# A change to a kernel

A Trainium2 kernel in raw Bass. Each change is traced through the code before it is run; then its result is given, and at the end why.

## The inputs

From the reference program:

~~~python
D_MODEL = 1024
BATCH = 1
SEQ = 512
DEPTH = 1
N_META = 16
SB_BLOCK = 128
PAD = SB_BLOCK - N_META
SB_HEADS = 8
SB_HEAD_DIM = 64
SB_WIDTH = SB_HEADS * SB_HEAD_DIM
DN_HEADS = 8
DN_HEAD_DIM = 64
DN_WIDTH = DN_HEADS * DN_HEAD_DIM
DN_CONV = 4
DN_CHUNK = 64
PEER_HEADS = 8
PEER_N_KEYS = 128
PEER_N_EXPERTS = PEER_N_KEYS * PEER_N_KEYS
PEER_QUERY_DIM = 256
PEER_HALF = PEER_QUERY_DIM // 2
PEER_TOPK = 16
PEER_TOKEN_BLOCK = 256
EPS = 1e-6
IN_SPLITS = [SB_WIDTH, SB_WIDTH, SB_WIDTH, 3 * DN_WIDTH, DN_WIDTH, DN_HEADS, DN_HEADS, D_MODEL, D_MODEL]
IN_COLS = sum(IN_SPLITS)
kernel_name = "hybrid_stickbreak_gdn_peer_block"
_drawn_inputs = setup_inputs
def setup_inputs(seed: int = 0) -> dict:
    key = jax.random.key(seed)
    ks = jax.random.split(key, 20)
    f32 = jnp.float32
    def nrm(k, shape, s):
        return jax.random.normal(k, shape, f32) * s
    dt = jnp.exp(jax.random.uniform(ks[8], (DEPTH, DN_HEADS), f32, np.log(1e-3), np.log(1e-1)))
    return {
        "x": nrm(ks[0], (BATCH, SEQ, D_MODEL), 1.0),
        "meta_tokens": nrm(ks[1], (N_META, D_MODEL), 1.0),
        "norm1_g": 1.0 + nrm(ks[2], (DEPTH, D_MODEL), 0.02),
        "w_in": nrm(ks[3], (DEPTH, D_MODEL, IN_COLS), D_MODEL ** -0.5),
        "sb_q_norm_g": 1.0 + nrm(ks[4], (DEPTH, SB_HEAD_DIM), 0.02),
        "sb_k_norm_g": 1.0 + nrm(ks[5], (DEPTH, SB_HEAD_DIM), 0.02),
        "dn_conv_w": nrm(ks[6], (DEPTH, DN_CONV, 3 * DN_WIDTH), DN_CONV ** -0.5),
        "dn_a_log": jnp.log(jax.random.uniform(ks[7], (DEPTH, DN_HEADS), f32, 1.0, 16.0)),
        "dn_dt_bias": dt + jnp.log(-jnp.expm1(-dt)),
        "dn_out_norm_g": 1.0 + nrm(ks[9], (DEPTH, DN_HEAD_DIM), 0.02),
        "w_sb_out": nrm(ks[10], (DEPTH, SB_WIDTH, D_MODEL), SB_WIDTH ** -0.5),
        "w_dn_out": nrm(ks[11], (DEPTH, DN_WIDTH, D_MODEL), DN_WIDTH ** -0.5),
        "w_o": nrm(ks[12], (DEPTH, D_MODEL, D_MODEL), D_MODEL ** -0.5),
        "norm2_g": 1.0 + nrm(ks[13], (DEPTH, D_MODEL), 0.02),
        "peer_w_q": nrm(ks[14], (DEPTH, D_MODEL, PEER_HEADS * PEER_QUERY_DIM), D_MODEL ** -0.5),
        "peer_sub_keys": nrm(ks[15], (DEPTH, 2, PEER_N_KEYS, PEER_HALF), PEER_HALF ** -0.5),
        "peer_u": nrm(ks[16], (DEPTH, PEER_N_EXPERTS, D_MODEL), D_MODEL ** -0.5),
        "peer_v": nrm(ks[17], (DEPTH, PEER_N_EXPERTS, D_MODEL), 0.5),
    }
def setup_inputs(seed=0):
    import zlib
    import numpy as np
    out = dict(_drawn_inputs(seed))
    spreads = {}
    factors = {'sb_q_norm_g': 4.344, 'sb_k_norm_g': 4.16, 'dn_out_norm_g': 2.833}
    for name, (base, spread) in spreads.items():
        noise = np.random.default_rng([zlib.crc32(name.encode()), seed]).standard_normal(out[name].shape)
        drawn = base * np.exp(spread * noise) if base else spread * noise
        out[name] = __import__('jax').numpy.asarray(drawn.astype(out[name].dtype))
    for name, factor in factors.items():
        out[name] = (out[name] * factor).astype(out[name].dtype)
    return out
~~~

## The kernel

This version passes the check below. Parts that the changes do not touch are left out, as marked.

~~~python
import math
from contextlib import ExitStack
import concourse.bass as bass
from concourse import mybir
ALU = mybir.AluOpType
ACT = mybir.ActivationFunctionType
F32 = mybir.dt.float32
F32R = mybir.dt.float32r
F16 = mybir.dt.float16
U32 = mybir.dt.uint32
AX_X = mybir.AxisListType.X
P = 128
D = 1024
DC = D // P
META = 16
SEQ = 512
TOK = META + SEQ
NT = SEQ // P
HEADS = 8
HD = 64
PAIRS = HEADS // 2
EPS = 1e-6
RING = 4
KEYS = 128
TOPK = 16
HK = HEADS * TOPK
# ... lines 27 to 114 left out
def input_projections(nc, c, xT, w_v, w_full, w_xonly, w_ba, gains, gates_dram):
    with ExitStack() as own:
        sb = lambda name, shape, dt=F32: c["sb"](own, name, shape, dt)
        sem = lambda name: own.enter_context(nc.semaphore(name))
# ... lines 119 to 200 left out
        def _(dve):
# ... lines 202 to 209 left out
            nc.vector.tensor_tensor(ba_l[:, :, :], ba_w[:, :, :], ba_h[:, :, :].bitcast(F32),
                                    ALU.subtract).then_inc(ba_split, 1)
            for k in range(DC):
                dve.wait_ge(x_hi, k + 1)
                nc.vector.tensor_tensor(xl[:, k, :], x[:, k, :], xh[:, k, :].bitcast(F32),
                                        ALU.subtract).then_inc(x_lo, 1)
            def lo(slot, his):
                dve.wait_ge(st.hi, his)
                nc.vector.tensor_tensor(ring_l[:, slot, :, :], ring[:, slot, :, :],
                                        ring_h[:, slot, :, :].bitcast(F32), ALU.subtract).then_inc(st.lo, 1)
# ... lines 220 to 302 left out
def token_scalars(nc, c):
    with ExitStack() as own:
        sb = lambda name, shape: c["sb"](own, name, shape, F32)
        sem = lambda name: own.enter_context(nc.semaphore(name))
        shape = [P, NT + 1, HEADS]
        y, soft, decay = sb("dt_shifted", shape), sb("dt_soft", shape), sb("decay_rate", [P, HEADS])
# ... lines 309 to 311 left out
        beta_done, rate_done, shifted = sem("beta_done"), sem("rate_done"), sem("shifted")
# ... lines 313 to 318 left out
        def _(act):
# ... lines 320 to 322 left out
            act.wait_ge(shifted, 1)
# ... lines 324 to 330 left out
        def _(dve):
# ... lines 332 to 334 left out
            nc.vector.scalar_tensor_tensor(out=soft[:, :, :], in0=y[:, :, :], scalar=-1.0, in1=y[:, :, :],
                                           op0=ALU.mult, op1=ALU.max).then_inc(shifted, 1)
# ... lines 337 to 344 left out
            sums = ps[:, 0, 0:40].rearrange("p (n h) -> p n h", h=HEADS)
            totals = ps[:, 1, 0:40].rearrange("p (n h) -> p n h", h=HEADS)
            turn(nc.vector.tensor_copy(G, sums))
            turn.then(nc.vector.tensor_copy(last, totals))
            turn.then(nc.vector.tensor_tensor(tail, last, G, ALU.subtract))
# ... lines 350 to 375 left out
def head_pairs(nc, c):
    with ExitStack() as own:
        sb = lambda name, shape, dt=F32: c["sb"](own, name, shape, dt)
        sem = lambda name: own.enter_context(nc.semaphore(name))
# ... lines 380 to 418 left out
        S = {name: sem(name) for name in names}
# ... lines 420 to 456 left out
        def _(pool):
            with pool.Fori(0, PAIRS) as i:
# ... lines 459 to 483 left out
                def level(l):
                    for n in range(NT + 1):
                        if (l, n) not in LEVEL_TILES:
                            continue
# ... lines 488 to 490 left out
                        if l >= 3:
                            wait("y_ready", STEP_TILES.index((l - 2, n)) + 1)
# ... lines 493 to 498 left out
                for unit, a in UNITS:
                    if unit == "level" and a + 1 < LEVELS:
                        level(a + 1)
                    if unit == "soft" and ATT[a][1] > 0:
                        e, kb = ATT[a]
                        q0 = first_query(kb)
                        d = DIAG.index((e, kb))
# ... lines 506 to 522 left out
        def _(act):
            with act.Fori(0, PAIRS) as i:
# ... lines 525 to 564 left out
                for unit, a in UNITS:
                    if unit == "level":
                        for n in range(NT + 1):
                            if (a, n) not in STEP_TILES:
                                continue
                            t, r = STEP_TILES.index((a, n)), tile_rows(n)
# ... lines 571 to 605 left out
        def _(dve):
            with dve.Fori(0, PAIRS) as i:
# ... lines 608 to 620 left out
                for j in range(3, -1, -1):
                    for w in range(3):
                        raw, s = row(proj, i + (w + 1) * PAIRS), 3 - j
                        tap = cwp[:, w, j:j + 1]
                        if s == 0:
                            turn(nc.vector.tensor_scalar(conv[:, w, :], raw, tap, None, ALU.mult))
                            continue
                        dve.wait_ge(dve_steps, i * 9 + (s - 1) * 3 + w + 1)
                        last = nc.vector.scalar_tensor_tensor(out=conv[:, w, s:], in0=raw[:, 0:TOK - s], scalar=tap,
# ... lines 630 to 639 left out
                def grow_rows(n):
# ... lines 641 to 643 left out
                    for e in range(2):
                        last = nc.vector.tensor_scalar(dt_[0:r, n, e, 0:r], grow[:, e, :], ps_[0:r, 2, n, e:e + 1], 0.0,
                                                       ALU.subtract, ALU.min)
# ... lines 647 to 692 left out
                for n in range(NT + 1):
                    r = tile_rows(n)
                    wait("level_ready", n + 1)
                    inc(nc.vector.tensor_tensor(xx[0:r, n, :, 1, 0:r], both(c["ident"][0:r, 0:r], 2),
                                                ml[0:r, 0, n, :, 0:r], ALU.subtract), "xt_ready")
                for unit, a in UNITS:
                    if unit == "products":
                        for n in range(NT + 1):
                            if (a, n) not in STEP_TILES:
                                continue
                            t, r = STEP_TILES.index((a, n)), tile_rows(n)
# ... lines 704 to 706 left out
                            inc(nc.vector.tensor_tensor(part, part, bank[0:r, 6 + t % 2, 0:4 * r].rearrange(
                                "p (e w c) -> p e w c", e=2, w=2)[:, :, w0:, :], ALU.subtract), "x_updated")
# ... lines 709 to 720 left out
                for n in range(NT):
                    wait("state_product", n + 1)
                    if n == 0:
                        inc(nc.vector.tensor_copy(state[:, 1, :], bank[:, 3, 0:HD]), "state_ready")
                        continue
# ... lines 726 to 740 left out
        def _(pe):
            mm = nc.tensor.matmul
            with pe.Fori(0, PAIRS) as i:
# ... lines 744 to 795 left out
                for unit, a in UNITS:
                    tiles = [n for n in range(NT + 1) if (a, n) in STEP_TILES]
                    if unit == "level":
                        for n in tiles:
                            t, r = STEP_TILES.index((a, n)), tile_rows(n)
                            wait("level_ready", LEVEL_TILES.index((a, n)) + 1, alone=n == 0)
                            if a == 1:
                                wait("x_ready", NT + 1)
                            else:
                                wait("x_updated", STEP_TILES.index((a - 1, n)) + 1)
# ... lines 806 to 811 left out
                    elif unit == "products":
                        for n in tiles:
                            t, r = STEP_TILES.index((a, n)), tile_rows(n)
# ... lines 815 to 835 left out
                    elif unit == "cum":
                        e, kb = ATT[a]
                        r, q0 = tile_rows(kb), first_query(kb)
                        if kb:
                            wait("z_masked", DIAG.index((e, kb)) + 1)
# ... lines 841 to 844 left out
                        if kb < NT:
                            later = q0 + P if kb else 0
                            wait("later_ready", DIAG.index(ATT[a - 1]) + 1)
# ... lines 848 to 898 left out
def mix_and_add(nc, c, w_mixers, w_o, gates_dram, xT):
    with ExitStack() as own:
        sb = lambda name, shape, dt=F32: c["sb"](own, name, shape, dt)
        sem = lambda name: own.enter_context(nc.semaphore(name))
# ... lines 903 to 965 left out
        def _(dve):
            def lo(k):
                dve.wait_ge(st.hi, k + 1)
                nc.vector.tensor_tensor(ring_l[:, k % RING, :, :], ring[:, k % RING, :, :],
                                        ring_h[:, k % RING, :, :].bitcast(F32), ALU.subtract).then_inc(st.lo, 1)
            def mix_low(m):
                dve.wait_ge(mix_hi, m + 1)
                nc.vector.tensor_tensor(ml[:, m, :], parts[:, m % 2, 0, :], mh[:, m, :].bitcast(F32),
                                        ALU.subtract).then_inc(mix_lo, 1)
            for k in range(DC):
                dve.wait_ge(o_hi, k + 1)
                nc.vector.tensor_tensor(ol[:, k, :], mixer_out[:, k, :], oh[:, k, :].bitcast(F32),
                                        ALU.subtract).then_inc(o_lo, 1)
# ... lines 979 to 1020 left out
def peer_scores(nc, c, w_q, keys_dram):
    with ExitStack() as own:
        sb = lambda name, shape, dt=F32: c["sb"](own, name, shape, dt)
        sem = lambda name: own.enter_context(nc.semaphore(name))
# ... lines 1025 to 1036 left out
        n = 2 * HEADS
# ... lines 1038 to 1075 left out
        def _(dve):
# ... lines 1077 to 1082 left out
            for k in range(DC):
                dve.wait_ge(x_hi, k + 1)
                nc.vector.tensor_tensor(xl[:, k, :], work[:, k, :], xh[:, k, :].bitcast(F32),
                                        ALU.subtract).then_inc(x_lo, 1)
            def lo(slot, his):
                dve.wait_ge(st.hi, his)
                nc.vector.tensor_tensor(ring_l[:, slot, :, :], ring[:, slot, :, :],
                                        ring_h[:, slot, :, :].bitcast(F32), ALU.subtract).then_inc(st.lo, 1)
# ... lines 1091 to 1115 left out
            last.then_inc(summed, 1)
            pe.wait_ge(x_lo, DC)
            pe.wait_ge(keys_loaded, 16)
            def project(k, slot):
                pe.wait_ge(st.lo, k + 1)
                for ch in range(DC):
                    last = products(nc, ps[:, 2 + slot % 2, :], (ring_h[:, slot, ch, :], ring_l[:, slot, ch, :]),
                                    (xh[:, ch, :], xl[:, ch, :]), ch == 0, ch == DC - 1)
                last.then_inc(st.used, 1)
            def score(k, slot):
                pe.wait_ge(st.evacuated, k + 1)
                for t in range(NT):
                    last = nc.tensor.matmul(ps[:, 4 + slot % 2, t * P:(t + 1) * P],
                                            query[:, slot % 2, t * P:(t + 1) * P], keys[:, slot % 2, :], start=True,
                                            stop=True)
                last.then_inc(scored, 1)
            for r in range(RING):
                if r >= 2:
                    pe.wait_ge(st.evacuated, r - 1)
                project(r, r)
                if r >= 1:
                    if r >= 3:
                        pe.wait_ge(stored, r - 2)
                    score(r - 1, r - 1)
            with pe.Fori(1, n // RING) as i:
                for r in range(RING):
                    pe.wait_ge(st.evacuated, i * RING + (r - 1))
                    project(i * RING + r, r)
                    pe.wait_ge(stored, i * RING + (r - 2))
                    score(i * RING + (r - 1), (r - 1) % RING)
            pe.wait_ge(stored, n - 2)
            score(n - 1, RING - 1)
GATE_TOKENS = 8
PAIRS_A = 48
PAIRS_B = SEQ // GATE_TOKENS
BLOCK = 64
HALF_ROWS = KEYS * BLOCK
def experts(nc, c, acts_dram, gates_dram, u_dram, v_dram, out):
    R = 4
    N = KEYS
    with ExitStack() as own:
        sb = lambda name, shape, dt=F32: c["sb"](own, name, shape, dt)
        sem = lambda name: own.enter_context(nc.semaphore(name))
        raw = sb("raw", [P, R, D])
        wh, wl = sb("expert_hi", [P, R, D], F32R), sb("expert_lo", [P, R, D], F32R)
        acts = sb("gelu", [P, R, SEQ])
        mh, ml = sb("w_hi", [P, 2, SEQ], F32R), sb("w_lo", [P, 2, SEQ], F32R)
        first, second, high, low16 = (sb(name, [P, 2, GATE_TOKENS, KEYS], F16)
                                      for name in ("first_hot", "second_hot", "second_hi", "second_lo"))
        idx = sb("half_index", [P, HEADS, 2, TOPK], U32)
        pos = sb("top_position", [P, HEADS, TOPK], U32)
        rank = sb("half_rank", [P, 2, HEADS, TOPK], U32)
        total = sb("gate_total", [P, HEADS])
        part16 = sb("gate_part", [P, P], F16)
        rest = sb("gate_rest", [P, SEQ])
        shared = c["shared"]
        scores = c["scores"]
        at = 2 * HEADS * NT * KEYS
        def carve(shape):
            nonlocal at
            size = math.prod(shape)
            names = "abcd"[:len(shape)]
            view = shared[:, at:at + size].rearrange(f"p ({' '.join(names)}) -> p {' '.join(names)}",
                                                     **dict(zip(names, shape)))
            at += size
            return view
        cand = carve([HEADS, TOPK * TOPK])
        match = carve([2, HEADS, TOPK * TOPK])
        val = carve([HEADS, 2, TOPK])
        idxf = carve([HEADS, 2, TOPK])
        top = carve([HEADS, TOPK])
        rankf = carve([2, HEADS, TOPK])
        picked = carve([3, HK])
        whole = shared[:, at:at + P]
        rows = [shared[:, b * HALF_ROWS:(b + 1) * HALF_ROWS].rearrange("p (j t) -> p j t", t=BLOCK) for b in range(2)]
        acts_in = shared[:, 0:R * SEQ].rearrange("p (r t) -> p r t", t=SEQ)
        gates_in = shared[:, R * SEQ:2 * R * SEQ].rearrange("p (r t) -> p r t", t=SEQ)
        h, xh, xl = c["h"], c["x2h"], c["x2l"]
        ps = own.enter_context(nc.psum_tensor("psE", [P, 8, 512], F32))
        loaded = [sem(f"raw_loaded{r}") for r in range(R)]
        acts_stored = [sem(f"acts_stored{r}") for r in range(R)]
        rows_stored = [sem(f"rows_stored{b}") for b in range(2)]
        w_loaded = [sem(f"w_loaded{r}") for r in range(R)]
        names = """hi_done lo_done chunk_used gelu_done route_steps shifted exped picked_ready turned taken hot_ready
            high_ready low_ready gates_made gates_moved weighted w_hi_done w_lo_done y_done y_added out_stored""".split()
        S = {n: sem("e_" + n) for n in names}
        block = own.enter_context(nc.Block())
        @block.sync
        def _(sp):
            def load(s):
                r = s % R
                if s < N:
                    sp.dma_start(raw[:, r, :].rearrange("p (c i) -> p c i", i=P), u_dram[s]).then_inc(loaded[r], 16)
                else:
                    sp.dma_start(raw[:, r, :], v_dram[s - N]).then_inc(loaded[r], 16)
            def store_acts(j):
                sp.wait_ge(S["gelu_done"], j + 1)
                sp.dma_start(acts_dram[j], acts[:, j % R, :]).then_inc(acts_stored[j % R], 16)
            def store_rows(b):
                sp.wait_ge(S["gates_moved"], 2 * (BLOCK // GATE_TOKENS) * (b + 1))
                sp.dma_start(gates_dram[:, :, b * BLOCK:(b + 1) * BLOCK].rearrange("j i t -> i j t"),
                             rows[b % 2]).then_inc(rows_stored[b % 2], 16)
            def load_w(j):
                r = j % R
                if j >= R:
                    sp.wait_ge(S["w_lo_done"], j - R + 1)
                sp.dma_start(acts_in[:, r, :], acts_dram[j]).then_inc(w_loaded[r], 16)
                sp.dma_start(gates_in[:, r, :], gates_dram[j]).then_inc(w_loaded[r], 16)
            for s in range(R):
                load(s)
            per = BLOCK // GATE_TOKENS
            for s in range(N + 3):
                if s < N:
                    sp.wait_ge(S["lo_done"], s + 1)
                    load(s + R)
                if s >= 3:
                    store_acts(s - 3)
                b, rest_of = divmod(s - PAIRS_A - 4, per)
                if 1 <= b <= SEQ // BLOCK and rest_of == 0:
                    store_rows(b - 1)
            for b in range(2):
                sp.wait_ge(rows_stored[b], 16 * (SEQ // BLOCK // 2))
            for r in range(R):
                sp.wait_ge(acts_stored[r], 16 * (N // R))
            for j in range(R):
                load_w(j)
            for s in range(N, 2 * N - R):
                sp.wait_ge(S["lo_done"], s + 1)
                load(s + R)
                load_w(s - N + R)
            for m in range(DC):
                sp.wait_ge(S["y_added"], m + 1)
                sp.dma_start(out[m], h[:, m, :]).then_inc(S["out_stored"], 16)
            sp.wait_ge(S["out_stored"], 16 * DC)
        @block.scalar
        def _(act):
            def hi(s):
                act.wait_ge(loaded[s % R], 16 * (s // R + 1))
                if s >= R:
                    act.wait_ge(S["chunk_used"], s - R + 1)
                nc.scalar.activation(wh[:, s % R, :], raw[:, s % R, :], ACT.Copy).then_inc(S["hi_done"], 1)
            def gelu(j):
                act.wait_ge(S["chunk_used"], j + 1)
                if j >= R:
                    act.wait_ge(acts_stored[j % R], 16 * (j // R))
                nc.scalar.activation(acts[:, j % R, :], ps[:, 6 + j % 2, :], ACT.Gelu).then_inc(S["gelu_done"], 1)
            def exponents(i):
                act.wait_ge(S["shifted"], i + 1)
                nc.scalar.activation(picked[:, 2, :], picked[:, 2, :], ACT.Exp).then_inc(S["exped"], 1)
            def move(p):
                b, n = divmod(p, BLOCK // GATE_TOKENS)
                for g in range(2):
                    act.wait_ge(S["gates_made"], 2 * p + g + 1)
                    if b >= 2 and n == 0 and g == 0:
                        act.wait_ge(rows_stored[b % 2], 16 * (b // 2))
                    t0 = n * GATE_TOKENS + g * 4
                    nc.scalar.activation(rows[b % 2][:, :, t0:t0 + 4].rearrange("p j t -> p t j"),
                                         ps[:, 4 + g, :].rearrange("p (t j) -> p t j", j=KEYS), ACT.Copy,
                                         scale=1.0 / 4096).then_inc(S["gates_moved"], 1)
            def split_w(j):
                act.wait_ge(S["weighted"], j + 1)
                if j >= 2:
                    act.wait_ge(S["chunk_used"], N + j - 1)
                nc.scalar.activation(mh[:, j % 2, :], acts_in[:, j % R, :], ACT.Copy).then_inc(S["w_hi_done"], 1)
            for s in range(N + 3):
                hi(s)
                if s < PAIRS_A and s % 12 == 10:
                    exponents(s // 12)
                if s >= 3:
                    gelu(s - 3)
                    if 0 <= s - 3 - PAIRS_A < PAIRS_B:
                        move(s - 3 - PAIRS_A)
            split_w(0)
            for j in range(N):
                if j + 3 < N:
                    hi(N + j + 3)
                if j + 1 < N:
# ... lines 1293 to 1299 stand in the diff
                nc.gpsimd.tensor_tensor(low16[:, p % 2, :, :], second[:, p % 2, :, :], part,
                                        ALU.mult).then_inc(S["low_ready"], 1)
        @block.vector
        def _(dve):
            v = nc.vector
            def low(s):
# ... lines 1306 to 1329 stand in the diff
            def take(i):
                dve.wait_ge(S["turned"], i + 1)
                tokens = slice(i * P, (i + 1) * P)
                v.tensor_scalar(part16[:, :], ps[:, 2, tokens], 4096.0, None, ALU.mult)
                step(v.tensor_scalar(whole, ps[:, 2, tokens], 4096.0, None, ALU.mult))
                v.tensor_copy(ps[:, 3, tokens], part16[:, :])
# ... lines 1336 to 1349 stand in the diff
                along = lambda ap: ap.rearrange("p h (a b) -> p h a b", b=1).broadcast_to(grid)
                across = lambda ap: ap.rearrange("p h (a b) -> p h a b", a=1).broadcast_to(grid)
                square = lambda ap: ap.rearrange("p h (a b) -> p h a b", b=TOPK)
                v.tensor_copy(idxf, idx[:, :, :, :])
# ... lines 1354 to 1361 stand in the diff
                v.tensor_tensor(gate, top, top[:, :, 0:1].broadcast_to([P, HEADS, TOPK]),
                                ALU.subtract).then_inc(S["shifted"], 1)
                dve.wait_ge(S["shifted"], i + 1)
                step(v.tensor_copy(rankf, rank[:, :, :, :]))
                ranks = c["iotaf"][:, :].rearrange("p (h a b) -> p h a b", h=1, a=1).broadcast_to(grid)
# ... lines 1367 to 1382 stand in the diff
                v.tensor_tensor(gate, gate, total[:, :].rearrange("p (h a) -> p h a", a=1).broadcast_to([P, HEADS, TOPK]),
                                ALU.mult).then_inc(S["picked_ready"], 1)
                dve.wait_ge(S["picked_ready"], i + 1)
            def one_hot(p):
                if p >= 2:
                    dve.wait_ge(S["gates_made"], 2 * (p - 1))
                tokens = slice(p * GATE_TOKENS, (p + 1) * GATE_TOKENS)
                grid = [P, GATE_TOKENS, KEYS]
                keys = c["iota"][:, :].rearrange("p (a k) -> p a k", a=1).broadcast_to(grid)
                col = lambda k: ps[:, k, tokens].rearrange("p (t a) -> p t a", a=1).broadcast_to(grid)
                v.tensor_tensor(second[:, p % 2, :, :], keys, col(1), ALU.is_equal).then_inc(S["hot_ready"], 1)
                v.tensor_tensor(first[:, p % 2, :, :], keys, col(0), ALU.is_equal).then_inc(S["hot_ready"], 1)
                dve.wait_ge(S["hot_ready"], 2 * p + 1)
                v.tensor_tensor(high[:, p % 2, :, :], second[:, p % 2, :, :], col(3), ALU.mult).then_inc(S["high_ready"], 1)
            def weigh(j):
                dve.wait_ge(w_loaded[j % R], 32 * (j // R + 1))
                v.tensor_tensor(acts_in[:, j % R, :], acts_in[:, j % R, :], gates_in[:, j % R, :],
                                ALU.mult).then_inc(S["weighted"], 1)
            def low_w(j):
                dve.wait_ge(S["w_hi_done"], j + 1)
                v.tensor_tensor(ml[:, j % 2, :], acts_in[:, j % R, :], mh[:, j % 2, :].bitcast(F32),
# ... lines 1404 to 1416 stand in the diff
            weigh(1)
            low_w(0)
            for j in range(N):
                if j + 2 < N:
                    weigh(j + 2)
                if j + 3 < N:
                    low(N + j + 3)
                if j + 1 < N:
                    low_w(j + 1)
            for m in range(DC):
                dve.wait_ge(S["y_done"], m + 1)
                v.tensor_tensor(h[:, m, :], h[:, m, :], ps[:, m, :], ALU.add).then_inc(S["y_added"], 1)
        @block.tensor
        def _(pe):
            def activations(j):
                pe.wait_ge(S["lo_done"], j + 1)
                if j >= 2:
                    pe.wait_ge(S["gelu_done"], j - 1)
                for k in range(DC):
                    cols = slice(k * P, (k + 1) * P)
                    last = products(nc, ps[:, 6 + j % 2, :], (wh[:, j % R, cols], wl[:, j % R, cols]),
                                    (xh[:, k, :], xl[:, k, :]), k == 0, k == DC - 1)
                last.then_inc(S["chunk_used"], 1)
            def turn(i):
                pe.wait_ge(S["picked_ready"], i + 1)
                for k in range(3):
                    last = nc.tensor.transpose(ps[:, k, i * P:(i + 1) * P], picked[:, k, :], c["ident"][:, :])
                last.then_inc(S["turned"], 1)
            def gates(p):
                pe.wait_ge(S["hot_ready"], 2 * p + 2)
                pe.wait_ge(S["high_ready"], p + 1)
                pe.wait_ge(S["low_ready"], p + 1)
                for g in range(2):
                    if p >= 1:
                        pe.wait_ge(S["gates_moved"], 2 * p - 1 + g)
                    for q in range(4):
                        t = g * 4 + q
                        o = ps[:, 4 + g, q * KEYS:(q + 1) * KEYS]
                        nc.tensor.matmul(o, first[:, p % 2, t, :], high[:, p % 2, t, :], start=True, stop=False)
                        last = nc.tensor.matmul(o, first[:, p % 2, t, :], low16[:, p % 2, t, :], start=False, stop=True)
                    last.then_inc(S["gates_made"], 1)
            def outputs(j):
                pe.wait_ge(S["lo_done"], N + j + 1)
                pe.wait_ge(S["w_lo_done"], j + 1)
                for m in range(DC):
                    if j == 0 and m == 4:
                        pe.wait_ge(S["gates_moved"], 2 * PAIRS_B)
                    if j == 0 and m == 6:
                        pe.wait_ge(S["gelu_done"], N)
                    cols = slice(m * P, (m + 1) * P)
                    last = products(nc, ps[:, m, :], (wh[:, j % R, cols], wl[:, j % R, cols]),
                                    (mh[:, j % 2, :], ml[:, j % 2, :]), j == 0, j == N - 1)
                    if j == N - 1:
                        last.then_inc(S["y_done"], 1)
                if j < N - 1:
                    last.then_inc(S["chunk_used"], 1)
            for j in range(N):
                activations(j)
                if j < PAIRS_A + 1 and j % 12 == 0 and j > 0:
                    turn(j // 12 - 1)
                if PAIRS_A <= j < PAIRS_A + PAIRS_B:
                    gates(j - PAIRS_A)
            for j in range(N):
                outputs(j)
def build(nc, ap, out):
    gates = nc.dram_tensor("mix_gates", (2 * DC, P, SEQ), F32).ap()
    gate_rows = nc.dram_tensor("expert_gates", (KEYS, KEYS, SEQ), F32).ap()
    acts = nc.dram_tensor("expert_acts", (KEYS, KEYS, SEQ), F32).ap()
    with ExitStack() as ctx:
        c = {"sb": lambda own, name, shape, dt=F32: own.enter_context(nc.sbuf_tensor(name, shape, dt))}
        c["dma_sem"] = lambda name: ctx.enter_context(nc.semaphore(name))
        build_constants(nc, ctx, c)
        persistent(nc, ctx, c)
        load_small(nc, c, ap)
        with ExitStack() as mixing:
            c["mixed"] = c["sb"](mixing, "mixed", [P, DC, SEQ])
            with ExitStack() as mixers:
                mixer_buffers(nc, mixers, c)
                input_projections(nc, c, ap["xT"], ap["w_v"], ap["w_full"], ap["w_xonly"], ap["w_ba"], ap["gain1"],
                                  gates)
                token_scalars(nc, c)
                head_pairs(nc, c)
                clear_semaphores(nc)
            mix_and_add(nc, c, ap["w_mixers"], ap["w_o"], gates, ap["xT"])
        c["x2h"], c["x2l"] = (c["sb"](ctx, name, [P, DC, SEQ], F32R) for name in ("x2h", "x2l"))
        c["shared"] = c["sb"](ctx, "shared", [P, 2 * HALF_ROWS])
        c["scores"] = c["shared"][:, 0:NT * 2 * HEADS * KEYS].rearrange("p (n s k) -> p n s k", n=NT, k=KEYS)
        peer_scores(nc, c, ap["w_q"], ap["keys"])
        experts(nc, c, acts, gate_rows, ap["peer_u"], ap["peer_v"], out)
def clear_semaphores(nc):
    numbers = sorted(nc.released_uncleared_semaphores)
    with nc.Block() as block:
        @block.gpsimd
        def _(pool):
            first = 0
            for k, number in enumerate(numbers):
                if k + 1 == len(numbers) or numbers[k + 1] != number + 1:
                    pool.sem_clear(range(numbers[first], number + 1))
                    first = k + 1
def persistent(nc, ctx, c):
    sb = c["sb"]
    c["gains"] = sb(ctx, "gains", [P, DC])
    c["small"] = sb(ctx, "small", [P, 28])
    c["conv_w"] = sb(ctx, "conv_w", [P, 3, PAIRS, 4])
    c["h"] = sb(ctx, "h", [P, DC, SEQ])
def mixer_buffers(nc, ctx, c):
    sb = c["sb"]
    c["proj"] = sb(ctx, "proj", [P, 16, TOK])
    c["qz"] = sb(ctx, "qz", [P, 8, SEQ])
    c["v"] = sb(ctx, "v", [P, NT + 1, SEQ])
    c["ba"] = sb(ctx, "ba", [P, NT + 1, 16])
    c["scalars"] = sb(ctx, "scalars", [P, 6, NT + 1, HEADS])
def load_small(nc, c, ap):
    with ExitStack() as own:
        loaded = own.enter_context(nc.semaphore("smalls_loaded"))
        scaled = own.enter_context(nc.semaphore("gain_scaled"))
        block = own.enter_context(nc.Block())
        @block.sync
        def _(sp):
            sp.dma_start(c["small"][:, :], ap["small"]).then_inc(loaded, 16)
            sp.dma_start(c["conv_w"][:, :, :, :], ap["conv_w"]).then_inc(loaded, 16)
            sp.wait_ge(loaded, 32)
        @block.vector
        def _(dve):
            dve.wait_ge(loaded, 32)
            nc.vector.tensor_scalar(c["small"][:, 16:17], c["small"][:, 16:17], HD ** -0.5, None,
# ... lines 1543 to 1584 left out
~~~

## The check

Each version is built for the chip and then run in the instruction-level simulator with its race detector on. The run must end, and the outputs must be finite and agree with the reference within bounds. A version can fail by a data race, a semaphore race, a deadlock, NaN or inf, wrong values, a read of memory that it has not written, or a refusal by the build. The simulator fills memory that was never written with NaN and refuses most reads of bytes that still belong to an earlier tile. The race detector takes semaphore waits and drains, with what follows from them, as order. Queue order serves between TensorE's matmuls and transposes, except in the row-tile case below; on another engine it does not order a compute instruction's write after an earlier compute instruction's read, whatever the distance. It also counts as data races, when nothing orders them, two engines on one PSUM bank and 32-partition quadrant, reads included; two matmuls from different row tiles of one tiling mode into one bank and quadrant; and two Pool instructions in which different Q7 cores both read or both write the same 16 partitions, the cores being counted from each operand's start partition. A wait on an engine's compute instruction covers its earlier compute instructions. Most reads of SBUF or PSUM bytes last written under another tensor's name are refused, padding included.

## Change 1, to the kernel above

~~~diff
--- before.py
+++ after.py
@@ -1293,7 +1293,13 @@
                     split_w(j + 1)
         @block.gpsimd
         def _(pool):
-            for p in range(PAIRS_B):
+            for s in range(N):
+                pool.wait_ge(S["hi_done"], s + 1)
+                nc.gpsimd.tensor_tensor(wl[:, s % R, :], raw[:, s % R, :], wh[:, s % R, :].bitcast(F32),
+                                        ALU.subtract).then_inc(S["lo_done"], 1)
+                p = s - PAIRS_A - 1
+                if not 0 <= p < PAIRS_B:
+                    continue
                 pool.wait_ge(S["hot_ready"], 2 * p + 1)
                 part = rest[:, p * GATE_TOKENS:(p + 1) * GATE_TOKENS].rearrange("p (t a) -> p t a", a=1).broadcast_to(
                     [P, GATE_TOKENS, KEYS])
@@ -1306,24 +1312,20 @@
                 dve.wait_ge(S["hi_done"], s + 1)
                 v.tensor_tensor(wl[:, s % R, :], raw[:, s % R, :], wh[:, s % R, :].bitcast(F32),
                                 ALU.subtract).then_inc(S["lo_done"], 1)
-            ahead = iter(range(N))
-            low_next = lambda: low(next(ahead))
             count = 0
             def step(last):
                 nonlocal count
                 count += 1
                 last.then_inc(S["route_steps"], 1)
                 dve.wait_ge(S["route_steps"], count)
-            def best(values, found, index, lo8, middle, end):
+            def best(values, found, index, lo8):
                 for x, o in zip(values, found):
                     last = v.max(o[:, lo8:lo8 + 8], x)
                 step(last)
-                middle()
                 for x, o, n in zip(values, found, index):
                     last = v.max_index(n[:, lo8:lo8 + 8], o[:, lo8:lo8 + 8], x)
                 step(last)
                 if lo8 == 0:
-                    end()
                     for x, o in zip(values, found):
                         last = v.match_replace(x, o[:, 0:8], x, -3.0e38)
                     step(last)
@@ -1336,14 +1338,11 @@
                 v.tensor_tensor(rest[:, tokens], whole, part16[:, :], ALU.subtract).then_inc(S["taken"], 1)
                 dve.wait_ge(S["taken"], i + 1)
             def route(i):
-                nothing = lambda: None
                 halves = [(hh, k) for hh in range(HEADS) for k in range(2)]
                 s = scores[:, i, :, :]
-                low_next()
                 for lo8 in (0, 8):
                     best([s[:, 2 * hh + k, :] for hh, k in halves], [val[:, hh, k, :] for hh, k in halves],
-                         [idx[:, hh, k, :] for hh, k in halves], lo8, low_next, low_next)
-                    low_next()
+                         [idx[:, hh, k, :] for hh, k in halves], lo8)
                     if lo8 == 8 and i > 0:
                         take(i - 1)
                 grid = [P, HEADS, TOPK, TOPK]
@@ -1354,8 +1353,7 @@
                 step(v.tensor_tensor(square(cand), along(val[:, :, 0, :]), across(val[:, :, 1, :]), ALU.add))
                 for lo8 in (0, 8):
                     best([cand[:, hh, :] for hh in range(HEADS)], [top[:, hh, :] for hh in range(HEADS)],
-                         [pos[:, hh, :] for hh in range(HEADS)], lo8, nothing, low_next)
-                    low_next()
+                         [pos[:, hh, :] for hh in range(HEADS)], lo8)
                 v.tensor_scalar(rank[:, 0, :, :], pos[:, :, :], 4, None, ALU.logical_shift_right)
                 v.tensor_scalar(rank[:, 1, :, :], pos[:, :, :], 15, None, ALU.bitwise_and)
                 gate = picked[:, 2, :].rearrange("p (h k) -> p h k", k=TOPK)
@@ -1367,16 +1365,13 @@
                 for k in range(2):
                     last = v.tensor_tensor(square(match[:, k, :, :]), ranks, along(rankf[:, k, :, :]), ALU.is_equal)
                 step(last)
-                low_next()
                 for k in range(2):
                     last = v.tensor_tensor(square(match[:, k, :, :]), square(match[:, k, :, :]),
                                            across(idxf[:, :, k, :]), ALU.mult)
                 step(last)
-                low_next()
                 for k in range(2):
                     v.tensor_reduce(picked[:, k, :].rearrange("p (h k) -> p h k", k=TOPK), square(match[:, k, :, :]),
                                     AX_X, ALU.add)
-                low_next()
                 dve.wait_ge(S["exped"], i + 1)
                 step(v.tensor_reduce(total[:, :], gate, AX_X, ALU.add))
                 step(v.reciprocal(total[:, :], total[:, :]))
@@ -1404,13 +1399,9 @@
                                 ALU.subtract).then_inc(S["w_lo_done"], 1)
             for i in range(NT):
                 route(i)
-            low_next()
             take(NT - 1)
             for p in range(PAIRS_B):
                 one_hot(p)
-                low_next()
-            for s in ahead:
-                low(s)
             for s in range(N, N + 3):
                 low(s)
             weigh(0)
~~~

### Trace

1. Hunks in order.
 - Pool: the loop becomes `for s in range(N)`. Each trip waits on `hi_done`, writes `wl[:, s % R, :]` from `raw` and `wh`, and increments `lo_done`. For p = s - 49 in 0..63 it then does the old `low16` work.
 - DVE helpers: `ahead`/`low_next` go, and `best` loses its two callbacks; `low(s)` stays.
 - `route`: the `low_next` calls go in the first selection loop, in the second one, and around the `match` products and reductions.
 - Tail: the low_next before `take(NT - 1)`, the one after each `one_hot`, and the drain of `ahead` go. `for s in range(N, N + 3): low(s)` stays, so DVE still increments `lo_done` for s = 128 and up.

2. Legality of the Pool subtraction. Operands `raw`, `wh`, `wl` are [128, 1024] slices of SBUF tensors, and none is in PSUM. All start at partition 0, so each Q7 core keeps its own 16 partitions in this Pool instruction. `wh` and `wl` are F32R, with `wh` read through `.bitcast(F32)`, as in `low`. The Trainium skill lists elementwise tensor_tensor as a GpSimd operation and says nothing against an F32R output. No tensor is added, so space is unchanged.

3. Is each byte read by Pool ready? Trip s waits `hi_done` ≥ s+1. ACT's `hi(s)` waited `loaded[s % R]` before reading `raw` and writing `wh`. s=0: `hi_done` 1. s=60: slot 0, `hi_done` 61, load value 16*16=256. s=127: slot 3, `hi_done` 128. RAW closes on `pool.wait_ge(S["hi_done"], s + 1)`.

4. Is the overwrite of `wl` ordered after TensorE's read? For s=4, slot 0, `hi(4)` waits `chunk_used` ≥ 1, which `activations(0)` raises with its last matmul. For s=127, `hi(127)` waits ≥ 124, so `activations(123)`, the previous user of slot 3, is done. The reload of `raw` comes from `sp.wait_ge(S["lo_done"], s + 1)` followed by `load(s + R)`; this covers Pool's read provided the count means Pool's trip s. That proviso needs its own step.

5. Deadlock from Pool mixing the two jobs? At s=49, p=0, Pool needs `hot_ready` 1, hence `take(3)` done, hence `turned` 4. PE does `turn(3)` at j=48 after `activations(48)`, which needs `lo_done` 49, already posted by Pool's s=48. ACT posts `exponents(3)` at s=46, earlier than anything that needs j=48's results. `gates(0)` needs `low_ready` 1 from Pool s=49, which needs `hi(49)` with `chunk_used` 46. ACT's `move(0)` sits at s=51, after `hi(49)`. In the middle, p=30: Pool s=79, PE j=78, ACT `move(30)` at s=81; `hot_ready` 61 needs only `gates_made` 58. Last, p=63: Pool s=112, PE j=111, ACT s=114. `route(1)` reaches `take(0)`, needing `turned` 1 at j=12; that needs `gelu_done` 11, posted at ACT s=13, beyond `exponents(0)` at s=10 and before `exponents(1)` at s=22. No cycle.

6. Waits that leave with the removed DVE calls: only `dve.wait_ge(S["hi_done"], s + 1)` inside `low`. Do neighbours on DVE now lack a fence? In `best`, max → `step` → max_index → `step` → match_replace → `step` stays. `idxf` copy precedes a `step` on the `cand` add. Products on `match` are each stepped before the reduction reads them. `picked` reductions are followed by the `exped` wait and later by `picked_ready`. Between `one_hot(p)` and `one_hot(p+2)` the slot reuse waits `gates_made`, 2*(p+1) in that trip. No dependency used the removed wait; ordering there rests on `route_steps` and its siblings.

7. `low16` slot reuse on Pool: trip p waits `hot_ready` 2p+1, and DVE posted that after `gates_made` 2(p-1), so `gates(p-2)` is complete. Closed by `dve.wait_ge(S["gates_made"], 2 * (p - 1))`.

8. Who increments `lo_done`? Before, DVE alone, in order s=0..255. Now Pool posts for s=0..127 and DVE for s=128..255. Is DVE's first post ordered after Pool's 128th? DVE's `low(128)` waits `hi_done` ≥ 129. `hi(128)` waits `loaded[0]` ≥ 528 and `chunk_used` ≥ 125. `load(128)` is issued by sync at s=124 after `lo_done` ≥ 125. `chunk_used` 125 comes from `activations(124)`, after `lo_done` ≥ 125. ACT ahead of it does `hi(127)` and `gelu(124)`, which also needs only `chunk_used` 125. So the chain to `low(128)` reaches Pool trips 0..124 and stops there.

9. Can DVE's own queue supply the missing order? After `take(3)` it runs `one_hot(0..63)`, the last waiting `gates_made` 124, from `gates(61)` at PE j=109. That reaches Pool trips near s=110. Nothing in `low(128)` waits on Pool trips 125, 126, 127. Likewise `low(129)` needs `load(129)` (`lo_done` 126) and `chunk_used` 126, still short of trips 126 and 127.

10. Consequence with numbers. Suppose `lo_done` = 125, with `hi_done` already 128. Pool trip 125 is runnable, and so is, after `hi(128)`, DVE's `low(128)`. Either increment makes `lo_done` = 126. Sync's s=125 wait (≥126), releasing `load(129)` into `raw[:, 1]`, can thus be met by DVE while Pool still reads `raw[:, 1]`. PE's `activations(125)` wait, `lo_done` ≥ 126, can be met likewise while `wl[:, 1]` is unwritten. The engines are independent queues, so nothing else separates the two posts.

11. Would a usual schedule show it as bad data? Pool becomes runnable on trip 127 when `hi(127)` ends, at `chunk_used` 124, while DVE needs `chunk_used` 125; Pool has roughly one chunk of TensorE work in hand. Values probably stay right in one run, but the order is missing on every schedule.

12. Remaining places: `outputs(j)` waits `lo_done` ≥ N+j+1; DVE's posts there mix with Pool's last three in the same count. PSUM banks and roles are unchanged: DVE keeps its reads of banks 0..3, and Pool touches none.

13. Weighing: no deadlock, build fault or missing DVE fence was found. The one fault is the hand-over of `lo_done` from Pool to DVE at s=125..130, where two engines' unordered increments can satisfy the waits for 126 to 128. A data race on `raw`/`wl` follows only if the count is met early, so the semaphore report is expected first. Forecast: semaphore race.

Verdict before the run: it fails with a semaphore race (chance of passing: 8 in 100).

### Result

The version failed with a semaphore race.

~~~text
SemaphoreRace: DVE (I-8995) increments semaphore 102:e_lo_done from 128 to 129 and is not ordered after SP (I-5178)'s wait for it >= 126, which can be met by Pool (I-8025) (incremented it to 126) and also by this update: on hardware the wait may pass after either.
~~~

## Trying a fix

Steps 8 to 10 found this. DVE (I-8995) is likely `low(128)`, posting 129; SP (I-5178) wants >= 126, which Pool (I-8025) supplies. DVE's post needs an order after Pool's 128th, and one wait before its first `low` gives it for every reader.

~~~diff
--- before.py
+++ after.py
@@ -1403,4 +1403,5 @@
             for p in range(PAIRS_B):
                 one_hot(p)
+            dve.wait_ge(S["lo_done"], N)
             for s in range(N, N + 3):
                 low(s)
~~~

DVE's first post now follows all 128 Pool posts, so it follows the increments counted by every wait for up to 128, on SP and on TensorE alike; later posts are DVE's alone. The new risk is a deadlock, but Pool's trips 113 to 127 need only `hi_done`, and its last `hot_ready` count is posted before the wait. A second fault hidden in the moved subtraction remains possible, though none is found in the printed lines. Chance of passing: 91 in 100.

The patched version passed the check.

The run confirms that one wait on DVE gives the missing order; the patched version was not run on a chip. The patch cures the fault: `dve.wait_ge(S["lo_done"], N)` holds back DVE's first post until Pool's last is in, and Pool keeps the subtraction. It gives up the overlap of `low(128)` with Pool's trips 125 to 127, which the failing version allowed. No other place to mend shows in the printed lines.

## Why change 1 failed

The rule is that of a wait for at least a count: an increment that it did not count, but that could meet it in place of one that it counted, must come after the wait, or after the increments that it counted. It follows from the semaphore's keeping a sum and not who added to it. Before the change DVE alone posted `lo_done`, in sequence, so each count named one trip.

On a chip the engines run independently, as the Trainium skill states, so an early count could reload `raw[:, 1]` under Pool's read or let `activations(125)` read an unfinished `wl[:, 1]`. Harm is possible there, though likely rare; not run.

The trace in hindsight. Steps 8 and 9 decided it, and their conclusion holds: the chain to DVE's first post stops at Pool trip 124, and DVE's own queue brings nothing later. One detail of step 8 is wrong: `gelu(124)` needs more than `chunk_used` 125, since it also waits for `acts_stored[0]` ≥ 496. The last store counted there is `store_acts(120)`, which SP issues at s=123 after `lo_done` ≥ 124, so the chain reaches no later Pool trip. Step 10 named the very wait in the message. Recounted and found right: 528 for `loaded[0]`, 125 for `chunk_used`, slot 1 for `load(129)`, and `gates_made` 124 from `gates(61)` at j=109.

The message's counts fit step 11: Pool's posts came first in that run. The pass of the patched version, which keeps the Pool subtraction and the shortened DVE routing, settles for the simulator the doubts of steps 2, 5, 6 and 7: operand legality, deadlock, the dropped DVE calls and `low16` reuse. The early-count corruption of step 10 stays not run.

To carry over. When part of a counted stage moves to another engine while the rest stays, check at the hand-over that the first increment of the engine that posts later (here DVE) is ordered after every wait meant for the last increments of the engine that posts earlier (here Pool), or after those increments themselves; where it is neither, one wait on the full earlier count before the first later post supplies the order.
